# A change to a kernel

A Trainium2 kernel in raw Bass. Each change is traced through the code before it is run; then its result is given, and at the end why.

## The inputs

From the reference program:

~~~python
D_MODEL = 1024
BATCH = 1
SEQ = 512
DEPTH = 2
DEC_BATCH = 1
DEC_SEQ = 32
PAST_LEN = 512
CHUNK = 64
EPS = 1e-6
N_AB = (DEPTH + 1) // 2
N_C = DEPTH // 2
H_A = D_MODEL // 256
DK_A = 128
DV_A = 128
CONV_W = 4
A_QK = H_A * DK_A
A_V = H_A * DV_A
CONV_DIM = 2 * A_QK + A_V
H_B = D_MODEL // 256
HD_B = 128
B_W = H_B * HD_B
FOX_QBLK = 128
HQ_C = D_MODEL // 64
HKV_C = HQ_C // 4
G_C = HQ_C // HKV_C
HD_C = 64
WINDOW = 128
NB_C = WINDOW // CHUNK
H_X = 4
HD_X = 128
MEM_LEN = 256
D_FF = 4 * D_MODEL
AB_IN = CONV_DIM + A_V + 2 * H_A + 3 * B_W + H_B
AB_MIX = A_V + B_W
C_IN = (HQ_C + 2 * HKV_C) * HD_C
C_MIX = HQ_C * HD_C
kernel_name = 'hybrid_stream_gdn_fox_swa_step'
~~~

The reference program's inputs, by name, type and shape:

~~~text
x_prompt: float32 [1, 512, 1024]
mem_prompt: float32 [1, 256, 1024]
x_sample: float32 [1, 32, 1024]
state_gdn: float32 [1, 1, 4, 128, 128]
state_gdn_conv: float32 [1, 1, 3, 1536]
cache_fox_k: float32 [1, 1, 512, 4, 128]
cache_fox_v: float32 [1, 1, 512, 4, 128]
cache_fox_logf: float32 [1, 1, 512, 4]
cache_swa_k: float32 [1, 1, 128, 4, 64]
cache_swa_v: float32 [1, 1, 128, 4, 64]
cache_mem_k: float32 [2, 1, 256, 4, 128]
cache_mem_v: float32 [2, 1, 256, 4, 128]
g_mix: float32 [2, 1024]
w_in_ab: float32 [1, 1024, 3596]
conv_w_a: float32 [1, 4, 1536]
a_log_a: float32 [1, 4]
dt_bias_a: float32 [1, 4]
onorm_g_a: float32 [1, 128]
f_bias_b: float32 [1, 4]
w_out_ab: float32 [1, 1024, 1024]
w_in_c: float32 [1, 1024, 1536]
sinks_c: float32 [1, 16]
w_out_c: float32 [1, 1024, 1024]
g_mem: float32 [2, 1024]
w_xkv: float32 [2, 1024, 1024]
g_cross: float32 [2, 1024]
w_xq: float32 [2, 1024, 512]
w_xo: float32 [2, 512, 1024]
g_mlp: float32 [2, 1024]
w_up: float32 [2, 1024, 4096]
w_down: float32 [2, 4096, 1024]
g_final: float32 [1024]
~~~

## The kernel

This version passes the check below. Parts that the changes do not touch are left out, as marked.

~~~python
import concourse.bass as bass
from concourse import mybir
from contextlib import ExitStack
def build_program(nc, t):
    f32, f32r = mybir.dt.float32, mybir.dt.float32r
    ALU, ACT, AX = mybir.AluOpType, mybir.ActivationFunctionType, mybir.AxisListType
    D = t["x_prompt"].shape[2]
    NPT = t["x_prompt"].shape[1]
    NS = t["x_sample"].shape[1]
    N = NPT + NS
    HALF = N // 2
    KT = D // 128
    H = t["state_gdn"].shape[2]
# ... lines 14 to 16 left out
    PAD = CW - 1
# ... lines 18 to 24 left out
    TT = NPT // 128
    NTOK = TT + 1
    EPS = 1e-6
    BIG = 1e30
    TOK = [(j, 128 * j, 128) for j in range(TT)] + [(TT, NPT, NS)]
    UPAD = PAD + NPT + PAD + NS
    GATES = 3 * H
    LIN = {}
# ... lines 33 to 41 left out
        LIN[name] = (p, q, panels, tpp)
        DRAINED[name] = d
        p, q, d = p + panels, q + panels * tpp, d + panels * tpp // (2 if name[:3] == "mlp" else 1)
    PANELS = p
    def last_tile(name):
        return DRAINED[name] + LIN[name][2] * LIN[name][3]
    PER_LAYER = (2 + NB) * KT
    NORM_BASE = [0, KT, 2 * KT, PER_LAYER, PER_LAYER + KT, PER_LAYER + 2 * KT, 2 * PER_LAYER]
# ... lines 50 to 56 stand in the diff
    with ctx:
        def sem(name):
            return ctx.enter_context(nc.semaphore(name))
        cursor = [(nc.sbuf_base + 31) // 32 * 32]
        def place(name, shape, dt=f32, at=None):
            size = 4
            for n in shape[1:]:
                size *= n
            size = (size + 31) // 32 * 32
            if at is None:
                at = cursor[0]
                cursor[0] += size
            return nc.alloc_sbuf_tensor_at(name, shape, dt, offset=at)
        x = place("x", [128, KT, N])
        xh_at = cursor[0]
        xh = place("xh", [128, KT, N], f32r)
        xl_at = cursor[0]
# ... lines 74 to 84 left out
        ident = place("ident", [128, 128])
        ones = place("ones", [128, 128])
        upper = place("upper", [128, NPT])
        chunk_upper = place("chunk_upper", [128, 128])
        chunk_later = place("chunk_later", [128, 128])
        chunk_mask = place("chunk_mask", [128, 128])
# ... lines 91 to 96 stand in the diff
        NROW = 9 * KT + CW * NCONV + 1
        cols = place("cols", [128, NROW])
# ... lines 99 to 126 left out
        (ua, z, vb_f, kb_f, qb_f, vb_n, nF, PT0) = arena(
            ("ua", [128, NCONV, UPAD]), ("z", [128, H, N]),
            ("vb_f", [128, H, N]), ("kb_f", [128, H, N]), ("qb_f", [128, H, N]),
            ("vb_n", [128, NTOK, H * HD]), ("nF", [128, H, N]),
            ("PT0", [128, 2, 5 * 128]))
# ... lines 132 to 146 left out
        gates_start = peak[0] + 4 * 2 * N
# ... lines 148 to 157 left out
        more, end = region(gates_start)
        gates_raw = more("gates_raw", [128, NTOK, GATES])
        gate_tmp = more("gate_tmp", [128, NTOK, GATES])
        gates = more("gates", [128, NTOK, GATES])
# ... lines 162 to 176 stand in the diff
        mh, ml = mem_buf("mh", [128, KT, MEM], f32r), mem_buf("ml", [128, KT, MEM], f32r)
        kx_rows, vx_rows = mem_buf("kx_rows", [128, 2, H * HD]), mem_buf("vx_rows", [128, 2, H * HD])
# ... lines 179 to 193 left out
        LP = ctx.enter_context(nc.psum_tensor("LP", [128, 4, 512], f32))
        MP = ctx.enter_context(nc.psum_tensor("MP", [128, 4, 512], f32))
# ... lines 196 to 213 left out
        stored = sem("stored")
        relu_ready, hh_ready, hsq_ready, h_ready = (sem("relu_ready"), sem("hh_ready"), sem("hsq_ready"),
                                                    sem("h_ready"))
        gate_pe, gate_act, gate_dve = sem("gate_pe"), sem("gate_act"), sem("gate_dve")
        conv_act, conv_dve = sem("conv_act"), sem("conv_dve")
        turn_pe, turn_act = sem("turn_pe"), sem("turn_act")
        sc_ready, nm_ready, ex_ready, rr_ready = sem("sc_ready"), sem("nm_ready"), sem("ex_ready"), sem("rr_ready")
# ... lines 221 to 229 stand in the diff
        swa_loaded, swa_turned, swa_copied = sem("swa_loaded"), sem("swa_turned"), sem("swa_copied")
        y_scaled, y_turned, y_left, y_right, y_stored = (sem("y_scaled"), sem("y_turned"), sem("y_left"),
                                                         sem("y_right"), sem("y_stored"))
        arena_free = sem("arena_free")
        rows_pe, rows_act = sem("rows_pe"), sem("rows_act")
        head_sq, head_sum, head_ln, head_exp, head_mul = (sem("head_sq"), sem("head_sum"), sem("head_ln"),
# ... lines 236 to 239 left out
        s_zero, low_done = sem("s_zero"), sem("low_done")
# ... lines 241 to 244 left out
        def probs_of(u, columns):
            U = UNITS[u]
# ... lines 247 to 252 left out
        def fox_units(sample):
            out = []
            for h in range(H):
                hd = slice(h * HD, (h + 1) * HD)
                for j, a, P in (TOK[TT:] if sample else TOK[:TT]):
# ... lines 258 to 264 left out
                    out.append(unit(kind="fox", h=h, P=P, q=[qb_f[:, h, a:a + P]], keys=[keys], scale=HD ** -0.5,
                                    PT=PT0, v=v, D=HD, hi=xh[o], lo=xl[o]))
            return out
        def cross_units():
            out = []
            for h in range(0, H, 2):
                for j, a, P in TOK:
                    kT = kvT if j < TT else kxT
# ... lines 273 to 276 left out
                    out.append(unit(kind="cross", h=h, P=P, q=[q_x[:, g, a:a + P] for g in (h, h + 1)],
                                    keys=[[(kT[:, g, :], MEM)] for g in (h, h + 1)], scale=HD ** -0.5,
                                    PT=PTX, v=vv, D=HD, hi=xh[o], lo=xl[o]))
# ... lines 280 to 307 left out
        group("cross1", cross_units())
        def out_bank(U, u):
# ... lines 310 to 340 stand in the diff
        IN_B = (2, 3, 4, 5, 0, 1)
        def loads_of(name):
            l = int(name[-1]) if name[-1].isdigit() else 0
            if name in ("in_a", "in_b", "in_c", "mem0", "mem1", "xq0", "xq1", "out0", "out1"):
# ... lines 345 to 353 left out
        def _(sp):
# ... lines 355 to 449 left out
        def _(pool):
            n = [0]
            def step(inst):
                inst.then_inc(mask_done, 1)
                n[0] += 1
                pool.wait_ge(mask_done, n[0])
            def low_parts(s, need):
                pool.wait_ge(w_hi, need)
                pool.tensor_tensor(wl[s][:, :], stage[s][:, :], wh[s][:, :].bitcast(f32), ALU.subtract
                                   ).then_inc(w_lo, 1)
            def select(m, pattern, base, mult, op, fill):
                step(pool.affine_select(out=m, in_=m, pattern=pattern, base=base, channel_multiplier=mult,
                                        compare_op=op, fill=fill))
# ... lines 463 to 486 left out
            for n_, s in enumerate(LEVELS):
                part = level[:, n_, :].rearrange("p (b r c) -> p b r c", r=2, c=s)[:, :, 1, :]
                step(pool.memset(part, 1.0))
            for n_, s in enumerate(LEVELS):
                part = level[:, n_, :].rearrange("p (b r c) -> p b r c", r=2, c=s)[:, :, 1, :]
# ... lines 492 to 494 left out
            step(pool.iota(dist_s[:, :], [[-1, WIN + NS]], base=WIN, channel_multiplier=1,
                           allow_small_or_imprecise_dtypes=True))
            for n_, s in enumerate(LEVELS):
                part = level[:, n_, :].rearrange("p (b r c) -> p b r c", r=2, c=s)[:, :, 1, :]
# ... lines 499 to 506 stand in the diff
        def _(pe):
            TOKENS = ((0, HALF), (HALF, N))
            def block(slot, s, col, k, first, last, kt, halves, X):
                for n_, (w, part) in enumerate(((wh, 0), (wh, 1), (wl, 0))):
# ... lines 511 to 544 left out
            def one_pair(name, i, X, ready=None, kt=KT, halves=TOKENS, after_first=None, order=None,
                         between=None):
                p0, _, _, tpp = LIN[name]
# ... lines 548 to 731 left out
            pe.wait_ge(ol_ready, GROUP["fox_s"][0] + GROUP["fox_s"][1])
# ... lines 733 to 849 stand in the diff
                    for f in range(2 * H, 3 * H):
# ... lines 851 to 953 left out
        def _(act):
            n = [0]
            def step(inst):
                inst.then_inc(act_step, 1)
                n[0] += 1
            def settled():
                act.wait_ge(act_step, n[0])
            def store(dst, src):
                act.dma_start(dst, src).then_inc(stored, 16)
                STORES[0] += 1
# ... lines 964 to 1147 left out
            def head_rstd(f, scale):
# ... lines 1149 to 1151 left out
                act.activation(buf[:, :].rearrange("p (a n) -> p a n", a=2),
                               MP[:, 2 * (f % 2):2 * (f % 2) + 2, 0:HALF], ACT.Ln, bias=eps_col[:, :], scale=scale
                               ).then_inc(head_ln, 1)
                act.wait_ge(head_ln, f + 1)
                act.activation(buf[:, :], buf[:, :], ACT.Exp, scale=-0.5).then_inc(head_exp, 1)
# ... lines 1157 to 1214 stand in the diff
            for h in range(H + 2):
                if h < H:
                    head_square(2 * H + h, o_a[:, h, :])
# ... lines 1218 to 1344 left out
        def _(dve):
            n = [0]
            def step(inst):
                inst.then_inc(dve_step, 1)
                n[0] += 1
                return n[0]
            def after(count):
                dve.wait_ge(dve_step, count)
# ... lines 1353 to 1394 left out
                        dve.tensor_scalar(nm[0:P, u % 3, :], nm[0:P, u % 3, :], U["scale"], None, ALU.mult
                                          ).then_inc(nm_ready, 1)
# ... lines 1397 to 1532 left out
            for f in range(NCONV):
# ... lines 1534 to 1539 left out
                for i in range(CW):
                    if i == 0:
                        dve.tensor_scalar(b, ua[:, f, 0:NPT], conv_w(0, f), None, ALU.mult)
                        inst = dve.tensor_scalar(e, ua[:, f, PAD + NPT:PAD + NPT + NS], conv_w(0, f), None, ALU.mult)
                    else:
# ... lines 1545 to 1547 left out
                        inst = dve.scalar_tensor_tensor(out=e, in0=ua[:, f, PAD + NPT + i:PAD + NPT + i + NS],
# ... lines 1549 to 1557 left out
            attention("fox_p", delta_scales)
# ... lines 1559 to 1644 stand in the diff
                    dve.wait_ge(head_exp, f + 1)
                    dve.scalar_tensor_tensor(out=o_a[:, h, :], in0=o_a[:, h, :], scalar=column(ONORM),
# ... lines 1647 to 1649 left out
                    dve.tensor_tensor(o_a[:, h, :], o_a[:, h, :], z[:, h, :], ALU.mult).then_inc(head_y, 1)
# ... lines 1651 to 1654 left out
            def layer_end(l):
                for T in range(KT):
# ... lines 1657 to 1659 left out
                    if T == 2:
                        dve.wait_ge(mem_act, (KT + 1) * l + 1)
                        for c in range(MEM // 128):
                            inst = dve.tensor_scalar(m_rows[:, c, :], m_rows[:, c, :], mem_rs[:, c:c + 1], None,
# ... lines 1664 to 1770 left out
    _, np_, d = s["x_prompt"]
    ns = s["x_sample"][1]
    _, _, h, dk, dv = s["state_gdn"]
    cw, cdim = s["state_gdn_conv"][2:]
    win, hkv, hdc = s["cache_swa_k"][2:]
    depth, _, mem, hx, hdx = s["cache_mem_k"]
# ... lines 1777 to 1789 left out
~~~

## The check

Each version is built for the chip and then run in the instruction-level simulator with its race detector on. The run must end, and the outputs must be finite and agree with the reference within bounds. A version can fail by a data race, a semaphore race, a deadlock, NaN or inf, wrong values, a read of memory that it has not written, or a refusal by the build. The simulator fills memory that was never written with NaN and refuses most reads of bytes that still belong to an earlier tile.

## Change 1, to the kernel above

~~~diff
--- before.py
+++ after.py
@@ -50,7 +50,7 @@
     LATE_FIRST = [4, 5, 6, 7, 0, 1, 2, 3]
     RES = {"out0": 1, "xo0": 2, "out1": 4, "xo1": 5}
     FIRST_MASKS = 4
-    MASKS = 15 + 6 + 3 + 6 + 6 + 2 + 6 + 2
+    MASKS = 15 + 6 + 3 + 6 + 6 + 2 + 6 + 2 + 1 + 3
     GATE_LOGF = 6
     STORES_TOTAL = 2 + 2 * NTOK + 2 + 2 + 4 + 4
     ctx = ExitStack()
@@ -91,6 +91,7 @@
         chunk_rows = place("chunk_rows", [128, 2, 128])
         LEVELS = [1, 2, 4, 8, 16, 32]
         level = place("level", [128, len(LEVELS), 128])
+        chunk_ident = place("chunk_ident", [128, 64])
         diag_mask = place("diag_mask", [128, 128])
         dist_p = place("dist_p", [128, 256])
         dist_s = place("dist_s", [NS, WIN + NS])
@@ -162,15 +163,28 @@
         lf_past = more("lf_past", [128, PAST // 128, H])
         peak[0] = max(peak[0], end[0])
         delta_buf, delta_end = region(delta_at)
-        o_a = delta_buf("o_a", [128, H, N])
-        LT, Tm, TmT, Xm, BT, kn, vbt, kbe, vnew = [
-            delta_buf(n, [128, H, 128]) for n in ("LT", "Tm", "TmT", "Xm", "BT", "kn", "vbt", "kbe", "vnew")]
+        LT, Tm, TmT, Xm = [[delta_buf(f"{n}{c}", [128, H, 64 if c < 2 else NS]) for c in range(3)]
+                           for n in ("LT", "Tm", "TmT", "Xm")]
+        BT = [delta_buf(f"BT{c}", [128, 2, H, 64 if c < 2 else NS]) for c in range(3)]
         dec = Xm
-        AT, um, wT, qe, kd = [delta_buf(n, [128, 2, H, 128]) for n in ("AT", "um", "wT", "qe", "kd")]
-        S = delta_buf("S", [128, 3, H, 128])
-        gsm = delta_buf("gsm", [128, 2, 16])
-        eg = delta_buf("eg", [128, 2, 2, H])
-        assert delta_end[0] <= gates_start
+        AT = [delta_buf(f"AT{j}", [128, H, 64 if j < TT else NS]) for j in range(NTOK)]
+        kd = [place(f"kd{j}", [128, H, 128], at=xh_at + 4 * H * 128 * j) for j in range(TT)] + [
+            delta_buf("kd_s", [128, H, 128])]
+        vbt = [place(f"vbt{j}", [128, H, 128], at=xl_at + 4 * H * 128 * j) for j in range(TT)] + [
+            delta_buf("vbt_s", [128, H, 128])]
+        um = [place(f"um{j}", [128, H, 128], at=xl_at + 4 * H * 128 * j) for j in range(TT)] + [
+            delta_buf("um_s", [128, H, 128])]
+        assert 4 * H * 128 * TT <= 4 * H * N
+        at = delta_end[0]
+        kbe = [delta_buf(f"kbe{j}", [128, H, 128]) for j in range(NTOK)]
+        wT = [place(f"wT{j}", [128, H, 128 if j < TT else NS], at=at + 4 * H * 128 * j) for j in range(NTOK)]
+        grow = delta_buf("grow", [128, 2, H, 128])
+        vnew = delta_buf("vnew", [128, H, 128])
+        S = delta_buf("S", [128, 4, H, 128])
+        gsm = delta_buf("gsm", [128, NTOK, 16])
+        eg = delta_buf("eg", [128, NTOK, 2, H])
+        o_a = ua[:, 2 * H:3 * H, 0:N]
+        assert delta_end[0] <= gates_start, (delta_end[0], gates_start)
         mem_buf, mem_end = region(delta_at + 4 * H * N)
         m_rows = mem_buf("m_rows", [128, 2, D])
         m_squares = place("m_squares", [128, D], at=mem_end[0])
@@ -221,9 +235,11 @@
         p_ready, second_ready, sink_ready = sem("p_ready"), sem("second_ready"), sem("sink_ready")
         tr_ready, pt_ready, o_ready, oh_ready, ol_ready = (sem("tr_ready"), sem("pt_ready"), sem("o_ready"),
                                                            sem("oh_ready"), sem("ol_ready"))
-        inv_pe, inv_act, inv_dve = [[sem(f"inv_{e}{half}") for half in range(2)] for e in ("pe", "act", "dve")]
+        inv_pe, inv_act, inv_dve, inv_pool = [[sem(f"inv_{e}{c}") for c in range(3)]
+                                              for e in ("pe", "act", "dve", "pool")]
         rec_pe, rec_act, rec_dve = sem("rec_pe"), sem("rec_act"), sem("rec_dve")
-        row_pe, row_act, row_dve = sem("row_pe"), sem("row_act"), sem("row_dve")
+        sum_pe, sum_act, sum_dve = sem("sum_pe"), sem("sum_act"), sem("sum_dve")
+        turn_done, turn_used, grow_used = sem("turn_done"), sem("turn_used"), sem("grow_used")
         s_loaded = sem("s_loaded")
         mem_loaded, mem_act, mem_dve, mem_pe = sem("mem_loaded"), sem("mem_act"), sem("mem_dve"), sem("mem_pe")
         cross_loaded, cross_turned, cross_copied = sem("cross_loaded"), sem("cross_turned"), sem("cross_copied")
@@ -310,31 +326,55 @@
             bank = MP[0:U["D"], 2 + u % 2, 0:U["P"] * U["G"]]
             return bank.rearrange("p (g n) -> p g n", g=U["G"]) if U["G"] > 1 else bank
         SIZES = LEVELS[1:]
-        INV = {"pe": ["gram", "turns"] + [f"{w}{s}" for s in SIZES for w in ("x", "delta")] + ["uw"],
-               "act": ["gram", "turns"] + [f"x{s}" for s in SIZES] + ["uw"],
-               "dve": ["gram", "lower1", "turns"] + [w for s in SIZES[:-1] for w in (f"lower{s}", f"delta{s}")] + [
-                   f"delta{SIZES[-1]}"]}
-        REC = {"pe": ["ws0", "ds0", "o0", "ws1", "ds1", "o1"], "dve": ["ws0", "ds0", "ws1", "ds1"]}
-        def count_of(steps, name, j):
-            return j * len(steps) + steps.index(name) + 1
-        def delta_order(j):
-            main = []
-            if j < NTOK:
-                main = [("rows",), (0, "gram"), (1, "gram"), (0, "turns"), (1, "turns"), (0, "x2"), (0, "delta2"),
-                        (1, "x2")]
-                for s in SIZES[1:]:
-                    main += [(0, f"x{s}"), (1, f"delta{s // 2}"), (0, f"delta{s}"), (1, f"x{s}")]
-                main += [(1, f"delta{SIZES[-1]}"), (0, "uw"), (1, "uw")]
-            rec = []
-            if j:
-                nch = 2 if TOK[j - 1][2] == 128 else 1
-                rec = [("rec", f"{w}{c}") for c in range(nch) for w in ("ws", "ds", "o")]
+        STREAM = {0: 0, 1: 1, 2: 0, 3: 1, TT: 2}
+        ROUND = {0: 0, 1: 0, 2: 1, 3: 1, TT: 0}
+        WIDTH = {j: 64 if P == 128 else P for j, a, P in TOK}
+        assert TT == 4 and NS <= 32
+        def sizes_of(j):
+            return [n for n in SIZES if 2 * n <= WIDTH[j]]
+        def steps_of(j):
+            sizes = sizes_of(j)
+            pe = ["gram", "turns"]
+            dve = ["lower", "gram"]
+            for n in sizes:
+                pe += [f"x{n}"] + ([f"dt{n}"] if n != sizes[-1] else []) + [f"dtt{n}"]
+                dve += ([f"dt{n}"] if n != sizes[-1] else []) + [f"dtt{n}"]
+            return pe + ["uw"], ["gram", "turns"] + [f"x{n}" for n in sizes] + ["uw"], dve
+        INV_PE, INV_ACT, INV_DVE = zip(*[steps_of(j) for j in (0, 1, TT)])
+        def count_of(steps, name, r):
+            return r * len(steps) + steps.index(name) + 1
+        CHUNKS = [(TT, 0)] + [(j, c) for j in range(TT) for c in range(2)]
+        TURNS = [(kind, j) for kind in ("k", "v", "g") for j in (0, 1, TT)] + [
+            ("w", 0), ("w", 1)] + [(kind, j) for kind in ("g", "k", "v", "w") for j in (2, 3)]
+        GROWS = [j for kind, j in TURNS if kind == "g"]
+        OUTS = [TT] + list(range(TT))
+        def delta_order():
             out = []
-            for i in range(max(len(main), 1)):
-                out += main[i:i + 1]
-                if i >= 3 and (i - 3) % 4 == 0 or not main:
-                    out, rec = out + rec[:1], rec[1:]
-            return out + rec
+            turns = [("turn",) + t for t in TURNS if t[0] != "w"]
+            recs = [("rec", name, j, c) for j, c in CHUNKS for name in ("ws", "ds", "o")]
+            for r, tiles in enumerate(((0, 1, TT), (2, 3))):
+                names = ["gram", "turns"] + [f"{w}{n}" for n in SIZES for w in ("x", "d")] + ["uw"]
+                later = [x for x in recs if r and x[2] in (0, 1, TT)]
+                for i, name in enumerate(names):
+                    for j in tiles:
+                        n = int(name[1:]) if name[0] in "xd" else 0
+                        if n and n not in sizes_of(j):
+                            continue
+                        out.append(("inv", name, j))
+                        if name == "uw" and j < TT:
+                            out.append(("turn", "w", j))
+                        if later and i:
+                            out.append(later.pop(0))
+                    if i < len(names) - 2 and turns and ROUND[turns[0][2]] == r:
+                        out.append(turns.pop(0))
+                out += later
+            return out + [x for x in recs if x[2] in (2, 3)]
+        DELTA = delta_order()
+        assert sum(x[0] == "turn" for x in DELTA) == len(TURNS)
+        def inv_bank(j, k):
+            return LP[:, 2 * STREAM[j] + k, :] if j < TT else MP[:, 2 + k, :]
+        def chunks_of(j):
+            return [slice(c * WIDTH[j], (c + 1) * WIDTH[j]) for c in range(2 if j < TT else 1)]
         MEM_PARTS = {4: (0, 1), 5: (2, 3, 4), 6: (5, 6, 7)}
         STORES = [0]
         block = ctx.enter_context(nc.Block())
@@ -499,8 +539,28 @@
                 select(part, [[2 * s, 64 // s], [0, s]], s - 1, -1, ALU.is_ge, 0.0)
             step(pool.memset(dist_p[0:64, 192:256], BIG))
             step(pool.memset(dist_p[64:128, 0:64], BIG))
+            step(pool.tensor_copy(level[64:128, :, 0:64], level[64:128, :, 64:128]))
+            step(pool.memset(chunk_ident[:, :], 0.0))
+            for c in range(2):
+                select(chunk_ident[:, :], [[-1, 64]], -64 * c, 1, ALU.not_equal, 1.0)
             assert n[0] == MASKS, n[0]
-            with pool.Fori(2, PANELS // 2) as i:
+            with pool.Fori(2, LIN["out0"][0] // 2 + 1) as i:
+                for s in range(2):
+                    low_parts(s, 2 * i + s + 1)
+            def level_mask(j, k):
+                s, r, P, C = STREAM[j], ROUND[j], TOK[j][2], WIDTH[j]
+                pool.wait_ge(inv_dve[s], count_of(INV_DVE[s], "lower", r))
+                if k >= 2:
+                    pool.wait_ge(inv_pe[s], count_of(INV_PE[s], f"x{SIZES[k - 2]}", r))
+                lower = level[0:P, k + 1, 0:C].rearrange("p (o n) -> p o n", o=1).to_broadcast([P, H, C])
+                pool.tensor_tensor(BT[s][0:P, k % 2, :, 0:C], LT[s][0:P, :, 0:C], lower, ALU.mult
+                                   ).then_inc(inv_pool[s], 1)
+            for what in DELTA:
+                if what[0] == "inv" and what[1] == "gram":
+                    level_mask(what[2], 0)
+                elif what[0] == "inv" and what[1][0] == "x" and int(what[1][1:]) < sizes_of(what[2])[-1]:
+                    level_mask(what[2], SIZES.index(int(what[1][1:])) + 1)
+            with pool.Fori(LIN["out0"][0] // 2 + 1, PANELS // 2) as i:
                 for s in range(2):
                     low_parts(s, 2 * i + s + 1)
         @block.tensor
@@ -733,117 +793,135 @@
             pe.wait_ge(head_mul, 2 * H)
             pe.wait_ge(conv_act, 2 + NCONV)
             pe.wait_ge(gate_act, 7)
-            def rows(j):
+            for j, a, P in TOK:
+                g4 = gates[0:P, j, H:2 * H]
+                for at, m in [(0, chunk_upper[0:P, 0:P]), (4, chunk_later[0:P, 0:P])]:
+                    pe.matmul(MP[0:P, 1, 16 * j + at:16 * j + at + 4], m, g4, start=True, stop=True,
+                              skip_group_check=True)
+                for c in range(len(chunks_of(j))):
+                    mm = pe.matmul(MP[:, 1, 16 * j + 8 + 4 * c:16 * j + 12 + 4 * c], chunk_rows[0:P, c, :], g4,
+                                   start=True, stop=True, skip_group_check=True)
+            mm.then_inc(sum_pe, 1)
+            def turn_in(kind, j):
                 _, a, P = TOK[j]
-                nch = 2 if P == 128 else 1
-                if j:
-                    pe.wait_ge(row_act, j)
-                if j >= 2:
-                    pe.wait_ge(rec_dve, count_of(REC["dve"], "ds1", j - 2))
-                    pe.wait_ge(rec_act, j - 1)
+                use = TURNS.index((kind, j))
+                if use:
+                    pe.wait_ge(turn_used, use)
                 for h in range(H):
-                    pe.matmul(MP[:, 0, h * P:h * P + P], gates[0:P, j, H + h:H + h + 1].to_broadcast([P, 128]),
-                              chunk_upper[0:P, 0:P], start=True, stop=True, skip_group_check=True)
-                g4 = gates[0:P, j, H:2 * H]
-                pe.matmul(MP[0:P, 3, 0:4], chunk_upper[0:P, 0:P], g4, start=True, stop=True, skip_group_check=True)
-                pe.matmul(MP[0:P, 3, 4:8], chunk_later[0:P, 0:P], g4, start=True, stop=True, skip_group_check=True)
-                for c in range(nch):
-                    mm = pe.matmul(MP[:, 3, 8 + 4 * c:12 + 4 * c], chunk_rows[0:P, c, :], g4,
-                                   start=True, stop=True, skip_group_check=True)
-                mm.then_inc(row_pe, 1)
-            def inverse(half, name, j):
+                    if kind == "w":
+                        p = chunks_of(j)[1]
+                        mm = pe.matmul(MP[:, 0, h * 64:h * 64 + 64], kbe[j][p, h, :], TmT[STREAM[j]][p, h, :],
+                                       start=True, stop=True, skip_group_check=True)
+                    elif kind == "g":
+                        mm = pe.matmul(MP[:, 0, h * P:h * P + P], gates[0:P, j, H + h:H + h + 1].to_broadcast([P, 128]),
+                                       chunk_upper[0:P, 0:P], start=True, stop=True, skip_group_check=True)
+                    else:
+                        source = ua[:, (H if kind == "k" else 2 * H) + h, a:a + P]
+                        mm = pe.transpose(MP[0:P, 0, 128 * h:128 * h + 128], source, ident[:, :])
+                mm.then_inc(turn_done, 1)
+            def inverse(name, j):
                 _, a, P = TOK[j]
-                b0, b1 = 2 * half, 2 * half + 1
-                heads = (2 * half, 2 * half + 1)
-                def dve_at(step_, jj=j):
-                    pe.wait_ge(inv_dve[half], count_of(INV["dve"], step_, jj))
-                def act_at(step_, jj=j):
-                    pe.wait_ge(inv_act[half], count_of(INV["act"], step_, jj))
+                s, r, C = STREAM[j], ROUND[j], WIDTH[j]
+                b0, b1, w, parts = inv_bank(j, 0), inv_bank(j, 1), H * C, chunks_of(j)
+                sizes = sizes_of(j)
+                def dve_at(step_):
+                    pe.wait_ge(inv_dve[s], count_of(INV_DVE[s], step_, r))
+                def act_at(step_, rr_=r):
+                    pe.wait_ge(inv_act[s], count_of(INV_ACT[s], step_, rr_))
                 def mm_(out, lhsT, rhs, start=True, stop=True):
                     return pe.matmul(out, lhsT, rhs, start=start, stop=stop, skip_group_check=True)
+                def each():
+                    return [(h, p) for h in range(H) for p in parts]
                 if name == "gram":
-                    if j:
-                        act_at("uw", j - 1)
-                        dve_at("delta32", j - 1)
-                    for i, h in enumerate(heads):
-                        g = gates[0:P, j, H + h:H + h + 1].to_broadcast([P, P])
-                        kT, qT = ua[:, H + h, a:a + P], ua[:, h, a:a + P]
-                        mm_(LP[0:P, b0, i * P:i * P + P], g, chunk_upper[0:P, 0:P], stop=False)
-                        mm_(LP[0:P, b0, i * P:i * P + P], ident[0:P, 0:P], chunk_mask[0:P, 0:P], start=False)
-                        mm_(LP[0:P, b0, (2 + i) * P:(3 + i) * P], gates[0:P, j, h:h + 1].to_broadcast([P, P]),
-                            ident[0:P, 0:P])
-                        mm_(LP[0:P, b1, i * P:i * P + P], kT, kT)
-                        mm = mm_(LP[0:P, b1, (2 + i) * P:(3 + i) * P], kT, qT)
+                    if r:
+                        act_at("uw", r - 1)
+                        pe.wait_ge(turn_used, TURNS.index(("w", j - 2)) + 1)
+                    for p in parts:
+                        m = chunk_mask[p, p].rearrange("p (o n) -> p o n", o=1).to_broadcast([C, H, C])
+                        mm_(b0[p, 0:w].rearrange("p (h n) -> p h n", h=H), ident[p, p], m, stop=False)
+                    for h, p in each():
+                        mm_(b0[p, h * C:h * C + C], gates[p, j, H + h:H + h + 1].to_broadcast([C, C]),
+                            chunk_upper[p, p], start=False)
+                    for h, p in each():
+                        mm_(b0[p, w + h * C:w + h * C + C], gates[p, j, h:h + 1].to_broadcast([C, C]), ident[p, p])
+                    for h, p in each():
+                        cols_ = slice(a + p.start, a + p.stop)
+                        out = b1[p, 0:2 * w].rearrange("p (t h n) -> p t h n", t=2, h=H)[:, :, h, :]
+                        mm = mm_(out, ua[:, H + h, cols_], ua[:, h:H + h + 1:H, cols_])
+                    mm.then_inc(inv_pe[s], 1)
                 elif name == "turns":
                     dve_at("gram")
-                    for i, h in enumerate(heads):
-                        pe.transpose(LP[0:P, b0, 128 * i:128 * i + 128], ua[:, H + h, a:a + P], ident[:, :])
-                        pe.transpose(LP[0:P, b0, 256 + 128 * i:384 + 128 * i], ua[:, 2 * H + h, a:a + P], ident[:, :])
-                        mm = pe.transpose(LP[0:P, b1, P * i:P * i + P], TmT[0:P, h, 0:P], ident[0:P, 0:P])
+                    for h, p in each():
+                        mm = mm_(b1[p, h * C:h * C + C], TmT[s][p, h, :], ident[p, p])
+                    mm.then_inc(inv_pe[s], 1)
                 elif name[0] == "x":
-                    s = int(name[1:])
-                    if s == 2:
+                    k = sizes.index(int(name[1:]))
+                    pe.wait_ge(inv_pool[s], r * len(sizes) + k + 1)
+                    if k:
+                        dve_at(f"dt{sizes[k - 1]}")
+                    else:
                         act_at("turns")
-                    dve_at(f"lower{s // 2}")
-                    for i, h in enumerate(heads):
-                        mm = mm_(LP[0:P, b0, i * P:i * P + P], BT[0:P, h, 0:P], Tm[0:P, h, 0:P])
-                elif name[:5] == "delta":
-                    act_at("x" + name[5:])
-                    dve_at("gram" if name == "delta2" else f"delta{int(name[5:]) // 2}")
-                    for i, h in enumerate(heads):
-                        if name != "delta32":
-                            mm_(LP[0:P, b1, i * P:i * P + P], TmT[0:P, h, 0:P], Xm[0:P, h, 0:P])
-                        mm = mm_(LP[0:P, b1, (2 + i) * P:(3 + i) * P], Xm[0:P, h, 0:P], TmT[0:P, h, 0:P])
+                    for h, p in each():
+                        mm = mm_(b0[p, h * C:h * C + C], BT[s][p, k % 2, h, :], Tm[s][p, h, :])
+                    mm.then_inc(inv_pe[s], 1)
+                elif name[0] == "d":
+                    k = sizes.index(int(name[1:]))
+                    act_at(f"x{sizes[k]}")
+                    if k:
+                        dve_at(f"dtt{sizes[k - 1]}")
+                    if k < len(sizes) - 1:
+                        for h, p in each():
+                            mm = mm_(b0[p, w + h * C:w + h * C + C], TmT[s][p, h, :], Xm[s][p, h, :])
+                        mm.then_inc(inv_pe[s], 1)
+                    for h, p in each():
+                        mm = mm_(b1[p, h * C:h * C + C], Xm[s][p, h, :], TmT[s][p, h, :])
+                    mm.then_inc(inv_pe[s], 1)
                 else:
-                    dve_at("delta32")
-                    for i, h in enumerate(heads):
-                        mm_(LP[0:P, b0, 128 * i:128 * i + 128], TmT[0:P, h, 0:P], vbt[0:P, h, :])
-                        mm = mm_(LP[:, b0, 256 + P * i:256 + P * i + P], kbe[0:P, h, :], TmT[0:P, h, 0:P])
-                mm.then_inc(inv_pe[half], 1)
-            def recurrence(name, j):
+                    dve_at(f"dtt{sizes[-1]}")
+                    pe.wait_ge(turn_used, max(TURNS.index(("k", j)), TURNS.index(("v", j))) + 1)
+                    for h, p in each():
+                        mm_(b0[p, 128 * h:128 * h + 128], TmT[s][p, h, :], vbt[j][p, h, :])
+                    for h in range(H):
+                        mm = mm_(b1[:, h * C:h * C + C], kbe[j][parts[0], h, :], TmT[s][parts[0], h, :])
+                    mm.then_inc(inv_pe[s], 1)
+            def recurrence(name, j, c):
                 _, a, P = TOK[j]
-                c, par = int(name[-1]), j % 2
-                C = 64 if P == 128 else P
-                r = slice(c * C, c * C + C)
+                q, p = CHUNKS.index((j, c)), chunks_of(j)[c]
                 old = 2 if j == TT else c
-                if name[:2] == "ws":
+                if name == "ws":
                     if c == 0:
-                        for half in range(2):
-                            pe.wait_ge(inv_act[half], count_of(INV["act"], "uw", j))
-                        pe.wait_ge(row_dve, j + 1)
-                        if j:
-                            pe.wait_ge(rec_dve, count_of(REC["dve"], "ds1", j - 1))
-                        else:
-                            pe.wait_ge(s_zero, 1)
-                        if j == TT:
-                            pe.wait_ge(s_loaded, 16)
+                        pe.wait_ge(inv_act[STREAM[j]], count_of(INV_ACT[STREAM[j]], "uw", ROUND[j]))
+                        if j < TT:
+                            pe.wait_ge(turn_used, TURNS.index(("w", j)) + 1)
+                    if q:
+                        pe.wait_ge(rec_dve, 2 * q)
                     else:
-                        pe.wait_ge(rec_dve, count_of(REC["dve"], "ds0", j))
+                        pe.wait_ge(s_loaded, 16)
+                        pe.wait_ge(sum_act, 1)
+                    if q == 1:
+                        pe.wait_ge(s_zero, 1)
                     for h in range(H):
-                        mm = pe.matmul(MP[0:P, 1, 128 * h:128 * h + 128], wT[:, par, h, 0:P], S[:, old, h, :],
+                        mm = pe.matmul(MP[0:P, 1, 128 * h:128 * h + 128], wT[j][:, h, 0:P], S[:, old, h, :],
                                        start=True, stop=True, skip_group_check=True)
-                elif name[:2] == "ds":
-                    pe.wait_ge(rec_dve, count_of(REC["dve"], f"ws{c}", j))
+                elif name == "ds":
+                    pe.wait_ge(rec_dve, 2 * q + 1)
                     for h in range(H):
-                        mm = pe.matmul(MP[:, 1, 128 * h:128 * h + 128], kd[r, par, h, :], vnew[r, h, :],
+                        mm = pe.matmul(MP[:, 1, 128 * h:128 * h + 128], kd[j][p, h, :], vnew[p, h, :],
                                        start=True, stop=True, skip_group_check=True)
                 else:
-                    if j and c == 0:
-                        pe.wait_ge(rec_act, j)
+                    if c == 0:
+                        pe.wait_ge(grow_used, GROWS.index(j) + 1)
+                        if OUTS.index(j):
+                            pe.wait_ge(rec_act, OUTS.index(j))
                     for h in range(H):
-                        o = MP[:, 2, P * h + c * C:P * h + c * C + C]
-                        pe.matmul(o, S[:, old, h, :], qe[:, par, h, r], start=True, stop=False, skip_group_check=True)
-                        mm = pe.matmul(o, vnew[r, h, :], AT[r, par, h, r], start=False, stop=True,
+                        o = MP[:, 2, P * h + p.start:P * h + p.stop]
+                        pe.matmul(o, S[:, old, h, :], ua[:, h, a + p.start:a + p.stop], start=True, stop=False,
+                                  skip_group_check=True)
+                        mm = pe.matmul(o, vnew[p, h, :], AT[j][p, h, :], start=False, stop=True,
                                        skip_group_check=True)
                 mm.then_inc(rec_pe, 1)
-            for j in range(NTOK + 1):
-                for what in delta_order(j):
-                    if what[0] == "rows":
-                        rows(j)
-                    elif what[0] == "rec":
-                        recurrence(what[1], j - 1)
-                    else:
-                        inverse(*what, j)
+            for what in DELTA:
+                {"inv": inverse, "turn": turn_in, "rec": recurrence}[what[0]](*what[1:])
             pe.wait_ge(rec_act, NTOK)
             def out0_reads(i):
                 if i == H:
@@ -1157,58 +1235,68 @@
             act.wait_ge(ol_ready, sum(GROUP["fox_s"]))
             act.wait_ge(stored, 16 * STORES[0])
             act.dma_start(S[:, 2, :, :], t["state_gdn"][0, 0].rearrange("h k v -> k h v")).then_inc(s_loaded, 16)
-            def rows(j):
+            act.wait_ge(sum_pe, 1)
+            small = MP[:, 1, 0:16 * NTOK].rearrange("p (j n) -> p j n", n=16)
+            for P, part in ((128, slice(0, TT)), (NS, slice(TT, NTOK))):
+                act.activation(gsm[0:P, part, 0:4], small[0:P, part, 0:4], ACT.Copy, scale=-1.0)
+                act.activation(gsm[0:P, part, 4:12], small[0:P, part, 0:8], ACT.Exp)
+            act.activation(eg[:, 0:TT, :, :].rearrange("p j c h -> p j (c h)"), small[:, 0:TT, 8:16], ACT.Exp)
+            act.activation(eg[:, TT, 0, :], small[:, TT, 8:12], ACT.Exp).then_inc(sum_act, 1)
+            act.wait_ge(sum_act, 1)
+            def turn_in(kind, j):
                 _, a, P = TOK[j]
-                nch, par = (2 if P == 128 else 1), j % 2
-                act.wait_ge(row_pe, j + 1)
-                act.activation(qe[:, par, :, 0:P], MP[:, 0, 0:H * P].rearrange("p (h n) -> p h n", h=H), ACT.Exp)
-                act.activation(gsm[0:P, par, 0:4], MP[0:P, 3, 0:4], ACT.Copy, scale=-1.0)
-                act.activation(gsm[0:P, par, 4:12], MP[0:P, 3, 0:8], ACT.Exp)
-                act.activation(eg[:, par, 0:nch, :].rearrange("p c h -> p (c h)"), MP[:, 3, 8:8 + 4 * nch], ACT.Exp
-                               ).then_inc(row_act, 1)
-            def inverse(half, name, j):
+                use = TURNS.index((kind, j))
+                if kind == "k":
+                    return
+                act.wait_ge(turn_done, use + 1)
+                if kind == "v":
+                    for h in range(H):
+                        inst = act.activation(vbt[j][0:P, h, :], MP[0:P, 0, 128 * h:128 * h + 128], ACT.Copy,
+                                              scale=gates[0:P, j, h:h + 1])
+                elif kind == "w":
+                    for c, bank in enumerate((inv_bank(j, 1), MP[:, 0, :])):
+                        inst = act.copy(wT[j][:, :, 64 * c:64 * c + 64],
+                                        bank[:, 0:H * 64].rearrange("p (h n) -> p h n", h=H))
+                else:
+                    m = GROWS.index(j)
+                    if m >= 2:
+                        act.wait_ge(grow_used, m - 1)
+                    inst = act.activation(grow[:, m % 2, :, 0:P],
+                                          MP[:, 0, 0:H * P].rearrange("p (h n) -> p h n", h=H), ACT.Exp)
+                inst.then_inc(turn_used, 1)
+            def inverse(name, j):
                 _, a, P = TOK[j]
-                b0, b1, par, h0 = 2 * half, 2 * half + 1, j % 2, 2 * half
-                hs = slice(h0, h0 + 2)
-                if name[:5] == "delta":
+                s, r, C = STREAM[j], ROUND[j], WIDTH[j]
+                b0, b1, w = inv_bank(j, 0), inv_bank(j, 1), H * C
+                if name[0] == "d":
                     return
-                act.wait_ge(inv_pe[half], count_of(INV["pe"], name, j))
-                def two_heads(bank, at, n_, rows_=P):
-                    return LP[0:rows_, bank, at:at + 2 * n_].rearrange("p (h n) -> p h n", h=2)
+                act.wait_ge(inv_pe[s], count_of(INV_PE[s], name, r))
+                def heads(bank, n_, rows_=P):
+                    return bank[0:rows_, 0:H * n_].rearrange("p (h n) -> p h n", h=H)
                 if name == "gram":
-                    act.wait_ge(row_act, j + 1)
-                    for i in range(2):
-                        inst = act.activation(dec[0:P, h0 + i, 0:P], LP[0:P, b0, i * P:i * P + P], ACT.Exp,
-                                              bias=gsm[0:P, par, h0 + i:h0 + i + 1])
+                    for h in range(H):
+                        inst = act.activation(dec[s][0:P, h, :], b0[0:P, h * C:h * C + C], ACT.Exp,
+                                              bias=gsm[0:P, j, h:h + 1])
                 elif name == "turns":
-                    act.copy(kn[0:P, hs, :], two_heads(b0, 0, 128))
-                    for i in range(2):
-                        act.activation(vbt[0:P, h0 + i, :], LP[0:P, b0, 256 + 128 * i:384 + 128 * i], ACT.Copy,
-                                       scale=gates[0:P, j, h0 + i:h0 + i + 1])
-                    inst = act.copy(Tm[0:P, hs, 0:P], two_heads(b1, 0, P))
+                    inst = act.copy(Tm[s][0:P, :, :], heads(b1, C))
                 elif name[0] == "x":
-                    inst = act.copy(Xm[0:P, hs, 0:P], two_heads(b0, 0, P))
+                    inst = act.copy(Xm[s][0:P, :, :], heads(b0, C))
                 else:
-                    act.copy(um[0:P, par, hs, :], two_heads(b0, 0, 128))
-                    inst = act.copy(wT[:, par, hs, 0:P], two_heads(b0, 256, P, 128))
-                inst.then_inc(inv_act[half], 1)
-            def recurrence(name, j):
+                    if j == TT:
+                        act.copy(wT[j][:, :, 0:P], heads(b1, P, 128))
+                    inst = act.copy(um[j][0:P, :, :], heads(b0, 128))
+                inst.then_inc(inv_act[s], 1)
+            def recurrence(name, j, c):
                 _, a, P = TOK[j]
-                if name == ("o1" if P == 128 else "o0"):
-                    act.wait_ge(rec_pe, count_of(REC["pe"], name, j))
+                if name == "o" and c == len(chunks_of(j)) - 1:
+                    act.wait_ge(rec_pe, 3 * CHUNKS.index((j, c)) + 3)
                     act.copy(o_a[:, :, a:a + P], MP[:, 2, 0:H * P].rearrange("p (h n) -> p h n", h=H)
                              ).then_inc(rec_act, 1)
-            for j in range(NTOK + 1):
-                for what in delta_order(j):
-                    if what[0] == "rows":
-                        rows(j)
-                    elif what[0] == "rec":
-                        recurrence(what[1], j - 1)
-                    else:
-                        inverse(*what, j)
-            act.wait_ge(rec_dve, count_of(REC["dve"], "ds0", TT))
+            for what in DELTA:
+                {"inv": inverse, "turn": turn_in, "rec": recurrence}[what[0]](*what[1:])
+            act.wait_ge(rec_dve, 2 * len(CHUNKS))
             store(t["o_p_gdn_state"][0, 0].rearrange("h k v -> k h v"), S[:, 0, :, :])
-            store(t["o_s_gdn_state"][0, 0].rearrange("h k v -> k h v"), S[:, 1, :, :])
+            store(t["o_s_gdn_state"][0, 0].rearrange("h k v -> k h v"), S[:, 3, :, :])
             act.wait_ge(rec_act, NTOK)
             act.wait_ge(stored, 16 * STORES[0])
             act.nop().then_inc(arena_free, 1)
@@ -1559,86 +1647,75 @@
             attention("fox_s")
             dve.wait_ge(gate_act, 7)
             dve.memset(S[:, 0, :, :], 0.0).then_inc(s_zero, 1)
-            def rows(j):
+            dve.wait_ge(sum_act, 1)
+            for P, part in ((128, slice(0, TT)), (NS, slice(TT, NTOK))):
+                inst = dve.tensor_tensor(gsm[0:P, part, 12:16], gates[0:P, part, 0:H], gsm[0:P, part, 4:8], ALU.mult)
+            inst.then_inc(sum_dve, 1)
+            dve.wait_ge(sum_dve, 1)
+            def turn_in(kind, j):
                 _, a, P = TOK[j]
-                par = j % 2
-                dve.wait_ge(row_act, j + 1)
-                dve.tensor_tensor(gsm[0:P, par, 12:16], gates[0:P, j, 0:H], gsm[0:P, par, 4:8], ALU.mult)
-                dve.tensor_tensor(qe[:, par, :, 0:P], qe[:, par, :, 0:P], ua[:, 0:H, a:a + P], ALU.mult
-                                  ).then_inc(row_dve, 1)
-            def inverse(half, name, j):
+                use = TURNS.index((kind, j))
+                if kind == "k":
+                    dve.wait_ge(turn_done, use + 1)
+                    kn = MP[0:P, 0, :].rearrange("p (h n) -> p h n", h=H)
+                    def over(at):
+                        return gsm[0:P, j, at:at + 4].rearrange("p (h o) -> p h o", o=1).to_broadcast([P, H, 128])
+                    dve.tensor_tensor(kbe[j][0:P, :, :], kn, over(12), ALU.mult)
+                    dve.tensor_tensor(kd[j][0:P, :, :], kn, over(8), ALU.mult).then_inc(turn_used, 1)
+                elif kind == "g":
+                    s = STREAM[j]
+                    dve.wait_ge(turn_used, use + 1)
+                    dve.wait_ge(inv_pe[s], count_of(INV_PE[s], "gram", ROUND[j]))
+                    qT = ua[:, 0:H, a:a + P]
+                    dve.tensor_tensor(qT, qT, grow[:, GROWS.index(j) % 2, :, 0:P], ALU.mult).then_inc(grow_used, 1)
+            def inverse(name, j):
                 _, a, P = TOK[j]
-                b0, b1, par, h0 = 2 * half, 2 * half + 1, j % 2, 2 * half
-                hs = slice(h0, h0 + 2)
-                def two_heads(bank, at):
-                    return LP[0:P, bank, at:at + 2 * P].rearrange("p (h n) -> p h n", h=2)
+                s, r, C = STREAM[j], ROUND[j], WIDTH[j]
+                b0, b1, w, sizes = inv_bank(j, 0), inv_bank(j, 1), H * C, sizes_of(j)
+                def heads(bank, at):
+                    return bank[0:P, at:at + w].rearrange("p (h n) -> p h n", h=H)
                 def over(m):
-                    return m.rearrange("p (o n) -> p o n", o=1).to_broadcast([P, 2, P])
-                def done(inst):
-                    inst.then_inc(inv_dve[half], 1)
-                def mask(s):
-                    return dve.tensor_tensor(BT[0:P, hs, 0:P], LT[0:P, hs, 0:P],
-                                             over(level[0:P, LEVELS.index(s), 0:P]), ALU.mult)
+                    return m.rearrange("p (o n) -> p o n", o=1).to_broadcast([P, H, C])
+                LT_, TmT_, dec_ = LT[s][0:P, :, :], TmT[s][0:P, :, :], dec[s][0:P, :, :]
                 if name == "gram":
-                    dve.wait_ge(inv_act[half], count_of(INV["act"], "gram", j))
-                    c = step(dve.tensor_tensor(LT[0:P, hs, 0:P], two_heads(b1, 0), dec[0:P, hs, 0:P], ALU.mult))
-                    d_ = step(dve.tensor_tensor(AT[0:P, par, hs, 0:P], two_heads(b1, 2 * P), dec[0:P, hs, 0:P],
-                                                ALU.mult))
+                    dve.wait_ge(inv_act[s], count_of(INV_ACT[s], "gram", r))
+                    c = step(dve.tensor_tensor(LT_, heads(b1, w), dec_, ALU.mult))
+                    dve.tensor_tensor(AT[j][0:P, :, :], heads(b1, 0), dec_, ALU.mult)
                     after(c)
-                    c = step(dve.tensor_tensor(LT[0:P, hs, 0:P], LT[0:P, hs, 0:P], two_heads(b0, 2 * P), ALU.mult))
+                    dve.tensor_tensor(LT_, LT_, heads(b0, w), ALU.mult).then_inc(inv_dve[s], 1)
+                    dve.wait_ge(inv_dve[s], count_of(INV_DVE[s], "lower", r))
+                    c = step(dve.tensor_tensor(TmT_, LT_, over(level[0:P, 0, 0:C]), ALU.mult))
                     after(c)
-                    c = step(mask(1))
-                    after(c)
-                    done(dve.tensor_tensor(TmT[0:P, hs, 0:P], over(ident[0:P, 0:P]), BT[0:P, hs, 0:P], ALU.subtract))
-                elif name == "turns":
-                    dve.wait_ge(inv_dve[half], count_of(INV["dve"], "gram", j))
-                    done(mask(2))
-                    dve.wait_ge(row_dve, j + 1)
-                    dve.wait_ge(inv_act[half], count_of(INV["act"], "turns", j))
-                    for i in range(2):
-                        dve.tensor_scalar(kbe[0:P, h0 + i, :], kn[0:P, h0 + i, :], gsm[0:P, par, 12 + h0 + i:13 + h0 + i],
-                                          None, ALU.mult)
-                        inst = dve.tensor_scalar(kd[0:P, par, h0 + i, :], kn[0:P, h0 + i, :],
-                                                 gsm[0:P, par, 8 + h0 + i:9 + h0 + i], None, ALU.mult)
-                    done(inst)
-                elif name[:5] == "delta":
-                    s = int(name[5:])
-                    dve.wait_ge(inv_pe[half], count_of(INV["pe"], name, j))
-                    dve.wait_ge(inv_dve[half], count_of(INV["dve"], "turns" if s == 2 else f"delta{s // 2}", j))
-                    if s < SIZES[-1]:
-                        dve.tensor_tensor(Tm[0:P, hs, 0:P], Tm[0:P, hs, 0:P], two_heads(b1, 0), ALU.subtract)
-                        done(mask(2 * s))
-                    done(dve.tensor_tensor(TmT[0:P, hs, 0:P], TmT[0:P, hs, 0:P], two_heads(b1, 2 * P), ALU.subtract))
-            def recurrence(name, j):
-                _, a, P = TOK[j]
-                c, par = int(name[-1]), j % 2
-                C = 64 if P == 128 else P
-                r = slice(c * C, c * C + C)
-                old, new = (2, 1) if j == TT else (c, 1 - c)
-                if name[0] == "o":
-                    return
-                dve.wait_ge(rec_pe, count_of(REC["pe"], name, j))
-                if name[:2] == "ws":
-                    inst = dve.tensor_tensor(vnew[r, :, :], um[r, par, :, :],
-                                             MP[r, 1, :].rearrange("p (h n) -> p h n", h=H), ALU.subtract)
-                else:
-                    if j or c:
-                        dve.wait_ge(rec_dve, count_of(REC["dve"], f"ws{c}", j))
+                    dve.tensor_tensor(TmT_, over(chunk_ident[0:P, 0:C]), TmT_, ALU.subtract).then_inc(inv_dve[s], 1)
+                elif name[0] == "d":
+                    k = sizes.index(int(name[1:]))
+                    names = [f"dt{sizes[k]}"] if k < len(sizes) - 1 else []
+                    for step_ in names + [f"dtt{sizes[k]}"]:
+                        dve.wait_ge(inv_pe[s], count_of(INV_PE[s], step_, r))
+                        if step_[:3] == "dtt":
+                            dve.wait_ge(inv_dve[s], count_of(INV_DVE[s], f"dtt{sizes[k - 1]}" if k else "gram", r))
+                            dve.tensor_tensor(TmT_, TmT_, heads(b1, 0), ALU.subtract).then_inc(inv_dve[s], 1)
+                        else:
+                            T_ = Tm[s][0:P, :, :]
+                            if k:
+                                dve.wait_ge(inv_dve[s], count_of(INV_DVE[s], f"dt{sizes[k - 1]}", r))
+                            dve.tensor_tensor(T_, T_, heads(b0, w), ALU.subtract).then_inc(inv_dve[s], 1)
+            def recurrence(name, j, c):
+                q, p = CHUNKS.index((j, c)), chunks_of(j)[c]
+                old, new = (2, 3) if j == TT else (c, 1 - c)
+                if name == "ws":
+                    dve.wait_ge(rec_pe, 3 * q + 1)
+                    dve.tensor_tensor(vnew[p, :, :], um[j][p, :, :], MP[p, 1, :].rearrange("p (h n) -> p h n", h=H),
+                                      ALU.subtract).then_inc(rec_dve, 1)
+                elif name == "ds":
+                    dve.wait_ge(rec_pe, 3 * q + 2)
                     for h in range(H):
                         inst = dve.scalar_tensor_tensor(out=S[:, new, h, :], in0=S[:, old, h, :],
-                                                        scalar=eg[:, par, c, h:h + 1],
+                                                        scalar=eg[:, j, c, h:h + 1],
                                                         in1=MP[:, 1, 128 * h:128 * h + 128], op0=ALU.mult, op1=ALU.add)
-                inst.then_inc(rec_dve, 1)
-            for j in range(NTOK + 1):
-                if j == NTOK:
-                    dve.wait_ge(s_loaded, 16)
-                for what in delta_order(j):
-                    if what[0] == "rows":
-                        rows(j)
-                    elif what[0] == "rec":
-                        recurrence(what[1], j - 1)
-                    else:
-                        inverse(*what, j)
+                    inst.then_inc(rec_dve, 1)
+            for what in DELTA:
+                {"inv": inverse, "turn": turn_in, "rec": recurrence}[what[0]](*what[1:])
             for h in range(H + 1):
                 if h < H:
                     f = 2 * H + h
~~~

### Trace

1. Hunks in order.
 - `MASKS` grows by `1 + 3`.
 - `chunk_ident` [128,64] is placed.
 - The delta buffers become per stream or per tile. `kd`, `vbt` and `um` move into `xh`/`xl`, `wT` overlays `kbe`, and `o_a` becomes a view of `ua`.
 - Semaphores: `inv_*` by three streams plus `inv_pool`; `sum_*`, `turn_*` and `grow_used` replace `row_*`.
 - `delta_order` becomes one list, `DELTA`.
 - Pool builds new masks, splits its panel loop and writes `BT`.
 - PE, ACT and DVE delta code is rewritten over LP 0-3 and MP 0-3, and the sample state ends in `S[:, 3]`.

2. Sizes: N = 512+32 = 544, H = 4, TT = 4, NTOK = 5. Pool adds one `tensor_copy`, one `memset` and two `select`s, which is 4 = 1+3. The select value is p - n - 64c, filled with 1 where zero, so `chunk_ident` is two stacked 64x64 identities. The copy puts block 64:128 of `level` into columns 0:64 of partitions 64:128, matching the folded layout.

3. Space.
 - LT, Tm, TmT and Xm total 10240 B, BT 5120, AT 4608, the three `_s` buffers 6144.
 - kbe is 10240, grow 4096, vnew 2048, S 8192, gsm 320, eg 160.
 - The sum is 51168. The old set was 8704+18432+20480+6144+128+64 = 53952, so the region shrinks and the `gates_start` assert holds.

4. Do `kd`, `vbt` and `um` overwrite the fox results? They span 4·2048 = 8192 B from `xh_at`/`xl_at`. Channels 0-3 take 4·544·4 = 8704 B. The fox slice `o` is left out, but `LATE_FIRST = [4, 5, 6, 7, 0, 1, 2, 3]` with `if i == H:` in `out0_reads` fits fox sitting in 4-7. Earlier PE reads precede these writes through `turn_done`.

5. `um[j]` and `vbt[j]` share bytes. ACT writes `um` after `inv_pe` "uw", incremented by the last matmul, and matmuls complete in order; all `vbt` reads are over by then. `wT[j]` overlays `kbe[j]`: for j < 4 it is written after `turn_done` of "w", which follows both kbe readers; for the sample, after "uw".

6. `o_a` overlays the v channels of `ua`. Tile j's output touches only columns a:a+P, and its v transpose came before its "uw". Tile 0's copy, made in round 1, leaves columns 256:512 for the v turns of tiles 2 and 3. Columns reach 544 of UPAD = 550. Whether something loaded after `arena_free` lands on `ua` is in lines left out.

7. `DELTA`: 13 names per round, so 11 turn slots. Round 0 needs 9 (k, v, g for 0, 1, 4), then w0, w1 behind their "uw". Round 1 needs g2, g3, k2, k3, v2, v3, then w2, w3. This equals `TURNS`, 19 entries. The 15 `later` recurrences fit in 12·2 slots.

8. Can `turn_used`, raised by both ACT and DVE, be met by the wrong increment? PE waits `turn_used >= use` before turn `use`, and a consumer waits `turn_done >= use + 1`. Only one increment is ever outstanding, so each value has one source. The same wait protects MP bank 0.

9. Counters, tile 0: PE steps are gram, turns, then x/dt/dtt for 2-16, x32, dtt32, uw: 2+14+1+... counted, 2 + (4·3 + 2) + 1 = 17. The PE code increments `dt` only if `k < len(sizes) - 1`, as the list does. DVE: lower, gram, 4·2+1 = 11 in all. The sample has sizes 2-16 (2·16 ≤ 32), with no dt16. Round 1 offsets by the list length.

10. Stream banks. gram fills b0 with w = 256: mask and cumulative sums in 0:256, beta in 256:512. Each quadrant's `start=True` mask precedes its `start=False` adds; later starts clear bits, not data. `ua[:, h:H + h + 1:H, cols_]` takes q then k, and DVE reads AT from 0 and LT from w, consistently.
 x overwrites b0 only after `dt` of the previous size was read. dt goes to b0 after ACT's x copy, and dtt to b1 after the previous dtt was read. uw follows `dtt` last. Round 1's gram waits for "uw" on ACT and turn "w", the last readers of b0 and b1.

11. The Trainium skill's PSUM page says two TensorE writes from different row tiles of one tiling mode into one bank and quadrant collide. In `b0`, and for turns and dtt in `b1`, the two chunks use row tiles 0 and 64 but write partitions 0:64 and 64:128, so quadrants differ. "uw" puts kbe products of row tile 0 into all of b1, after DVE has consumed dtt from both row tiles. "o" follows a 128-row matmul by a 64-row one into one region, in one accumulation group; the removed code issued this same pair.

12. `dec = Xm`: ACT's x2 copy follows x2, which PE issues after "turns", which waited for DVE "gram", the last dec reader. `LT` in round 1 is rewritten after PE's x32 waited on all five pool masks. `BT` slot k%2 for k ≥ 2 waits x{k-2}; round 1's first masks wait on "lower" of round 1, behind the earlier x steps.

13. MP bank 1: sums are read by ACT before `sum_act`, and the first "ws" waits for it. MP bank 2 is the sample's b0; its "uw" copy is waited on before "ws", hence before "o". Next outputs wait `rec_act` at `OUTS.index(j)`.

14. In-place scaling of q waits for "gram" on PE, so AT used raw q; "o" waits `grow_used`. grow's two slots are guarded by `grow_used >= m - 1`. vnew for chunk q is written after `rec_pe >= 3q + 1`, which follows the previous "o". S alternates 0 and 1; sample goes 2 to 3. Final `rec_dve` is 18 = 2·9.

15. Operands: each DVE instruction has at most one PSUM input, Pool touches SBUF only, and paired SBUF inputs start at the same partition.

16. Could Pool block? Its first loop runs through panels `LIN["out0"][0]` and the next, waiting on `w_hi`, before any mask. If the producer of those two `w_hi` values comes after delta on ACT or DVE, x2 would wait for ever. With two slots, those panels fit once the last input panels are consumed, before delta. The producer is left out, so this stays open, with no printed line showing failure. Afterwards every engine walks `DELTA` in one order, and each wait names an earlier item or an earlier part of the same one.

17. Weighing: no printed line yields a fault. The riskiest new access is `um` over `vbt` in `xl`, closed by ACT's `act.wait_ge(inv_pe[s], count_of(INV_PE[s], name, r))`. Residual doubts are Pool's `w_hi` order and hidden users of `ua`. The forecast is a pass.

Verdict before the run: it passes the check (chance of passing: 75 in 100).

### Result

The version passed the check. It also gave the right result on a Trainium2 chip.

## Why change 1 passed

A near version failed with a data race:

~~~text
PsumBankConflict: PSUM bank conflict (core 0): PE WRITE(LP) and the earlier PE WRITE(LP) both use PSUM bank 1, partitions 0-31, and nothing orders them: the earlier instruction is PE instruction #2122 and engine PE is only synchronized with PE instructions through #2110. PSUM collision: two Tensor Engine matmuls from different row tiles (stationary operands at SBUF partitions 0 and 64, tiling mode 64x128) write the same PSUM bank quadrant (partitions 0-127 and 0-127) without ordering. The PE array runs different row tiles of one tiling mode concurrently; on trn2 this is NRT error 1004 (PSUM_COLLISION) at 4 or more fp32 columns per matmul and silently wrong sums at 1-2 columns.
[cut]
~~~

From that version to this one (the hunks that bear on the fault; 2 others are left out):

~~~diff
--- before.py
+++ after.py
@@ -346,10 +346,10 @@
         CHUNKS = [(TT, 0)] + [(j, c) for j in range(TT) for c in range(2)]
         TURNS = [(kind, j) for kind in ("k", "v", "g") for j in (0, 1, TT)] + [
-            (kind, j) for kind in ("g", "k", "v") for j in (2, 3)]
+            ("w", 0), ("w", 1)] + [(kind, j) for kind in ("g", "k", "v", "w") for j in (2, 3)]
         GROWS = [j for kind, j in TURNS if kind == "g"]
         OUTS = [TT] + list(range(TT))
         def delta_order():
             out = []
-            turns = [("turn",) + t for t in TURNS]
+            turns = [("turn",) + t for t in TURNS if t[0] != "w"]
             recs = [("rec", name, j, c) for j, c in CHUNKS for name in ("ws", "ds", "o")]
             for r, tiles in enumerate(((0, 1, TT), (2, 3))):
@@ -362,4 +362,6 @@
                             continue
                         out.append(("inv", name, j))
+                        if name == "uw" and j < TT:
+                            out.append(("turn", "w", j))
                         if later and i:
                             out.append(later.pop(0))
@@ -807,5 +809,9 @@
                     pe.wait_ge(turn_used, use)
                 for h in range(H):
-                    if kind == "g":
+                    if kind == "w":
+                        p = chunks_of(j)[1]
+                        mm = pe.matmul(MP[:, 0, h * 64:h * 64 + 64], kbe[j][p, h, :], TmT[STREAM[j]][p, h, :],
+                                       start=True, stop=True, skip_group_check=True)
+                    elif kind == "g":
                         mm = pe.matmul(MP[:, 0, h * P:h * P + P], gates[0:P, j, H + h:H + h + 1].to_broadcast([P, 128]),
                                        chunk_upper[0:P, 0:P], start=True, stop=True, skip_group_check=True)
@@ -830,4 +836,5 @@
                     if r:
                         act_at("uw", r - 1)
+                        pe.wait_ge(turn_used, TURNS.index(("w", j - 2)) + 1)
                     for p in parts:
                         m = chunk_mask[p, p].rearrange("p (o n) -> p o n", o=1).to_broadcast([C, H, C])
@@ -873,14 +880,8 @@
                     dve_at(f"dtt{sizes[-1]}")
                     pe.wait_ge(turn_used, max(TURNS.index(("k", j)), TURNS.index(("v", j))) + 1)
-                    def w_part(p):
-                        for h in range(H):
-                            at = h * P + p.start
-                            mm = mm_(b1[:, at:at + C], kbe[j][p, h, :], TmT[s][p, h, :])
-                        return mm
-                    mm = w_part(parts[0])
                     for h, p in each():
-                        mm = mm_(b0[p, 128 * h:128 * h + 128], TmT[s][p, h, :], vbt[j][p, h, :])
-                    if len(parts) > 1:
-                        mm = w_part(parts[1])
+                        mm_(b0[p, 128 * h:128 * h + 128], TmT[s][p, h, :], vbt[j][p, h, :])
+                    for h in range(H):
+                        mm = mm_(b1[:, h * C:h * C + C], kbe[j][parts[0], h, :], TmT[s][parts[0], h, :])
                     mm.then_inc(inv_pe[s], 1)
             def recurrence(name, j, c):
@@ -1251,4 +1254,8 @@
                         inst = act.activation(vbt[j][0:P, h, :], MP[0:P, 0, 128 * h:128 * h + 128], ACT.Copy,
                                               scale=gates[0:P, j, h:h + 1])
+                elif kind == "w":
+                    for c, bank in enumerate((inv_bank(j, 1), MP[:, 0, :])):
+                        inst = act.copy(wT[j][:, :, 64 * c:64 * c + 64],
+                                        bank[:, 0:H * 64].rearrange("p (h n) -> p h n", h=H))
                 else:
                     m = GROWS.index(j)
~~~

The easiest place to break was the `uw` step for a 128-row tile. Its two chunk products contract over SBUF partitions 0:64 and 64:128, yet each fills all 128 output partitions.

The near version wrote both into `b1`, through `w_part(parts[0])` and `w_part(parts[1])`, at different columns and with no wait between. The message names LP bank 1, stationary partitions 0 and 64, and mode 64x128. LP bank 1 is `inv_bank(0, 1)`, so the pair is likely tile 0's two `w_part` calls.

The rule comes from the message and the PSUM page: different row tiles of one tiling mode must not write one bank and quadrant unordered. Disjoint columns do not help.

The passing version leaves only `kbe[j][parts[0], h, :]` in `b1`. Chunk 1 goes to `MP[:, 0, h * 64:h * 64 + 64]` as turn `w`, after `pe.wait_ge(turn_used, use)`, so that bank's former contents have been consumed. `b1` is likewise safe on entry: `dve_at(f"dtt{sizes[-1]}")` waits until the DVE has used the `dtt` products of both row tiles. For tiles 0 and 1 it is next overwritten, by round 1's gram, only after `pe.wait_ge(turn_used, TURNS.index(("w", j - 2)) + 1)`.

In `b0` the two row tiles write partitions 0:64 and 64:128, which are different quadrants.

The trace in hindsight. The forecast was right. Step 11 decided it, with step 8 for MP bank 0. Step 11 covers only chunk 0's product in `b1`; it does not connect chunk 1's row tile 64 to bank 0, nor follow `ds` and `o` as they alternate between row tiles. Waits on `rec_dve` separate those: `ds` of the next chunk waits `2 * q + 1`.

Recounted: 51168 and 53952 bytes, 17 PE and 11 DVE steps, 19 turns, 15 recurrences, final count 18.

Steps 4 and 6 leaned on left-out lines about the fox slices and `ua`, and step 16 on a guess about the `w_hi` producer. The pass settles these for the run made.

To carry over. When a change splits a contraction by SBUF partition halves, check every pair of matmuls of one tiling mode whose row tiles differ but whose outputs share a PSUM bank and quadrant, and require separate banks or quadrants, or one row tile for both, or a wait that covers the earlier matmul or an explicit drain between them.
